# Re-timing the expert-gather dot jobs against the scatter quarters, top-k units and value stream

A Trainium2 kernel in raw Bass, reviewed for correctness before it was run.

## The reference

~~~python
import jax, jax.numpy as jnp
from jax import lax
import numpy as np
D_MODEL = 1024
BATCH = 1
SEQ = 1024
DEPTH = 1
DEC_BATCH = 8
DEC_SEQ = 8
PAST_LEN = 8192
PAGE_SIZE = 128
RET_HEADS = 8
RET_DK = 64
RET_DV = D_MODEL // RET_HEADS
RET_CHUNK = 128
ROPE_BASE = 10000.0
LRU_WIDTH = D_MODEL
LRU_BLOCKS = 16
LRU_BW = LRU_WIDTH // LRU_BLOCKS
CONV_W = 4
LRU_C = 8.0
PEER_HEADS = 8
PEER_NKEYS = 128
PEER_N = PEER_NKEYS * PEER_NKEYS
PEER_DKEY = 256
PEER_HALF = PEER_DKEY // 2
PEER_TOPK = 16
PEER_BLOCK = 128
Q_W = RET_HEADS * RET_DK
V_W = RET_HEADS * RET_DV
IN_WIDTH = 2 * Q_W + 2 * V_W + 2 * LRU_WIDTH + 2 * D_MODEL
EPS = 1e-6
kernel_name = "hybrid_retention_rglru_peer_adaln_step"
F32 = jnp.float32
def rmsnorm(x, w):
    xf = x.astype(F32)
    y = xf * lax.rsqrt(jnp.mean(xf * xf, axis=-1, keepdims=True) + EPS)
    return (y * w.astype(F32)).astype(x.dtype)
def rope(t, pos):
    half = t.shape[-1] // 2
    inv = jnp.power(ROPE_BASE, -jnp.arange(half, dtype=F32) / half)
    ang = pos.astype(F32)[:, None] * inv[None, :]
    cos = jnp.cos(ang)[None, :, None, :]
    sin = jnp.sin(ang)[None, :, None, :]
    t1 = t[..., :half].astype(F32)
    t2 = t[..., half:].astype(F32)
    return jnp.concatenate([t1 * cos - t2 * sin, t1 * sin + t2 * cos], axis=-1)
def retention(q, k, v, S0):
    B, L, H, _ = q.shape
    dv = v.shape[-1]
    C = RET_CHUNK if L % RET_CHUNK == 0 else L
    nc = L // C
    log_g = jnp.log1p(-jnp.exp2(-5.0 - jnp.arange(H, dtype=F32)))
    idx = jnp.arange(C, dtype=F32)
    diff = idx[:, None] - idx[None, :]
    mask = jnp.where(diff[None] >= 0, jnp.exp(jnp.maximum(diff, 0.0)[None] * log_g[:, None, None]), 0.0)
    xi = jnp.exp((idx[:, None] + 1.0) * log_g[None, :])
    zeta = jnp.exp((C - 1.0 - idx[:, None]) * log_g[None, :])
    g_chunk = jnp.exp(C * log_g)
    def to_chunks(t):
        return t.astype(F32).reshape(B, nc, C, H, t.shape[-1]).transpose(1, 0, 2, 3, 4)
    def step(S, inp):
        qc, kc, vc = inp
        scores = jnp.einsum('bnhd,bmhd->bhnm', qc, kc) * mask
        o = (jnp.einsum('bhnm,bmhv->bnhv', scores, vc)
             + jnp.einsum('bnhd,bhdv->bnhv', qc, S) * xi[None, :, :, None])
        S = S * g_chunk[None, :, None, None] + jnp.einsum('bmhd,bmhv->bhdv', kc * zeta[None, :, :, None], vc)
        return S, o
    S, o = lax.scan(step, S0.astype(F32), (to_chunks(q), to_chunks(k), to_chunks(v)))
    o = o.transpose(1, 0, 2, 3, 4).reshape(B, L, H, dv)
    return o, S
def head_groupnorm(o, w):
    B, L = o.shape[:2]
    mean = jnp.mean(o, axis=-1, keepdims=True)
    var = jnp.mean(jnp.square(o - mean), axis=-1, keepdims=True)
    y = (o - mean) * lax.rsqrt(var + EPS)
    return y.reshape(B, L, -1) * w.astype(F32)
def causal_conv(x, buf, w, b):
    L = x.shape[1]
    xp = jnp.concatenate([buf.astype(x.dtype), x], axis=1)
    y = b + sum(xp[:, j:j + L] * w[j] for j in range(CONV_W))
    return y, xp[:, L:]
def rg_lru(xl, h0, w_a, b_a, w_x, b_x, lam):
    B, L, W = xl.shape
    xb = xl.reshape(B, L, LRU_BLOCKS, LRU_BW)
    r = jax.nn.sigmoid(jnp.einsum('blnd,nde->blne', xb, w_a).reshape(B, L, W) + b_a)
    i = jax.nn.sigmoid(jnp.einsum('blnd,nde->blne', xb, w_x).reshape(B, L, W) + b_x)
    log_a = (-LRU_C * jax.nn.softplus(-lam.astype(F32))) * r.astype(F32)
    a = jnp.exp(log_a)
    mult = jnp.sqrt(-jnp.expm1(2.0 * log_a))
    bterm = mult * (i * xl).astype(F32)
    bterm = bterm.at[:, 0].add(a[:, 0] * h0.astype(F32))
    def combine(e1, e2):
        a1, b1 = e1
        a2, b2 = e2
        return a1 * a2, a2 * b1 + b2
    _, h = lax.associative_scan(combine, (a, bterm), axis=1)
    return h.astype(xl.dtype), h[:, -1]
def peer(x, w_q, k1, k2, u_tab, v_tab):
    B, L, D = x.shape
    T = B * L
    xf = x.reshape(T, D)
    q = (xf @ w_q).reshape(T, PEER_HEADS, PEER_DKEY)
    s1 = jnp.einsum('thd,nd->thn', q[..., :PEER_HALF], k1).astype(F32)
    s2 = jnp.einsum('thd,nd->thn', q[..., PEER_HALF:], k2).astype(F32)
    v1, i1 = lax.top_k(s1, PEER_TOPK)
    v2, i2 = lax.top_k(s2, PEER_TOPK)
    cand = (v1[..., :, None] + v2[..., None, :]).reshape(T, PEER_HEADS, PEER_TOPK * PEER_TOPK)
    sc, pidx = lax.top_k(cand, PEER_TOPK)
    e1 = jnp.take_along_axis(i1, pidx // PEER_TOPK, axis=-1)
    e2 = jnp.take_along_axis(i2, pidx % PEER_TOPK, axis=-1)
    n_sel = PEER_HEADS * PEER_TOPK
    expert = (e1 * PEER_NKEYS + e2).reshape(T, n_sel)
    g = jax.nn.softmax(sc, axis=-1).reshape(T, n_sel).astype(x.dtype)
    n_blk = -(-T // PEER_BLOCK)
    pad = n_blk * PEER_BLOCK - T
    if pad > 0:
        xf = jnp.pad(xf, ((0, pad), (0, 0)))
        expert = jnp.pad(expert, ((0, pad), (0, 0)))
        g = jnp.pad(g, ((0, pad), (0, 0)))
    def blk(args):
        xb, eb, gb = args
        act = jax.nn.gelu(jnp.einsum('td,tkd->tk', xb, u_tab[eb]))
        return jnp.einsum('tk,tkd->td', gb * act, v_tab[eb])
    out = lax.map(blk, (xf.reshape(n_blk, PEER_BLOCK, D),
                        expert.reshape(n_blk, PEER_BLOCK, n_sel),
                        g.reshape(n_blk, PEER_BLOCK, n_sel)))
    return out.reshape(n_blk * PEER_BLOCK, D)[:T].reshape(B, L, D)
def layer(x, c, S0, h0, conv0, pos_offset, w_ada, b_ada, norm1_w, w_in, ret_gn_w, conv_w, conv_b,
          lru_wa, lru_ba, lru_wx, lru_bx, lru_lambda, w_out, norm2_w, peer_wq, peer_k1, peer_k2,
          peer_u, peer_v):
    B, L, _ = x.shape
    mod = jax.nn.silu(c) @ w_ada + b_ada
    sh1, sc1, g1, sh2, sc2, g2 = jnp.split(mod[:, None, :], 6, axis=-1)
    hn = rmsnorm(x, norm1_w) * (1.0 + sc1) + sh1
    proj = hn @ w_in
    widths = [Q_W, Q_W, V_W, V_W, LRU_WIDTH, LRU_WIDTH, D_MODEL, D_MODEL]
    points, acc = [], 0
    for wdt in widths[:-1]:
        acc += wdt
        points.append(acc)
    q, k, v, g_ret, x_lru, g_lru, gate_a, gate_b = jnp.split(proj, points, axis=-1)
    pos = jnp.arange(L, dtype=jnp.int32) + pos_offset
    q = rope(q.reshape(B, L, RET_HEADS, RET_DK), pos)
    k = rope(k.reshape(B, L, RET_HEADS, RET_DK), pos) * (RET_DK ** -0.5)
    o, S = retention(q, k, v.reshape(B, L, RET_HEADS, RET_DV), S0)
    ret_out = jax.nn.silu(g_ret) * head_groupnorm(o, ret_gn_w).astype(x.dtype)
    xl, conv_new = causal_conv(x_lru, conv0, conv_w, conv_b)
    hseq, h_last = rg_lru(xl, h0, lru_wa, lru_ba, lru_wx, lru_bx, lru_lambda)
    lru_out = hseq * jax.nn.gelu(g_lru)
    merged = jax.nn.sigmoid(gate_a) * ret_out + jax.nn.sigmoid(gate_b) * lru_out
    x = x + g1 * (merged @ w_out)
    hn2 = rmsnorm(x, norm2_w) * (1.0 + sc2) + sh2
    x = x + g2 * peer(hn2, peer_wq, peer_k1, peer_k2, peer_u, peer_v)
    return x, S, h_last, conv_new
def run_group(x, c, S0, h0, conv0, pos_offset, layer_weights, final_norm_w):
    Ss, hs, cs = [], [], []
    for l in range(DEPTH):
        x, S, h, cb = layer(x, c, S0[l], h0[l], conv0[l], pos_offset, *[w[l] for w in layer_weights])
        Ss.append(S.astype(x.dtype))
        hs.append(h.astype(x.dtype))
        cs.append(cb.astype(x.dtype))
    return rmsnorm(x, final_norm_w), jnp.stack(Ss), jnp.stack(hs), jnp.stack(cs)
def setup_inputs(seed: int = 0) -> dict:
    key = jax.random.key(seed)
    ks = jax.random.split(key, 32)
    nrm = lambda k, shape, s: jax.random.normal(k, shape, F32) * s
    gain = lambda k, shape: 1.0 + 0.05 * jax.random.normal(k, shape, F32)
    a0 = jax.random.uniform(ks[17], (DEPTH, LRU_WIDTH), F32, minval=0.9, maxval=0.999)
    return {
        "x_prompt": nrm(ks[0], (BATCH, SEQ, D_MODEL), 1.0),
        "x_sample": nrm(ks[1], (DEC_BATCH, DEC_SEQ, D_MODEL), 1.0),
        "c_prompt": nrm(ks[2], (BATCH, D_MODEL), 1.0),
        "c_sample": nrm(ks[3], (DEC_BATCH, D_MODEL), 1.0),
        "state_ret": nrm(ks[4], (DEPTH, DEC_BATCH, RET_HEADS, RET_DK, RET_DV), 0.5),
        "state_lru": nrm(ks[5], (DEPTH, DEC_BATCH, LRU_WIDTH), 0.5),
        "state_conv": nrm(ks[6], (DEPTH, DEC_BATCH, CONV_W - 1, LRU_WIDTH), 1.0),
        "w_ada": nrm(ks[7], (DEPTH, D_MODEL, 6 * D_MODEL), 0.5 * D_MODEL ** -0.5),
        "b_ada": nrm(ks[8], (DEPTH, 6 * D_MODEL), 0.01),
        "norm1_w": gain(ks[9], (DEPTH, D_MODEL)),
        "w_in": nrm(ks[10], (DEPTH, D_MODEL, IN_WIDTH), D_MODEL ** -0.5),
        "ret_gn_w": gain(ks[11], (DEPTH, V_W)),
        "conv_w": nrm(ks[12], (DEPTH, CONV_W, LRU_WIDTH), CONV_W ** -0.5),
        "conv_b": nrm(ks[13], (DEPTH, LRU_WIDTH), 0.01),
        "lru_wa": nrm(ks[14], (DEPTH, LRU_BLOCKS, LRU_BW, LRU_BW), LRU_BW ** -0.5),
        "lru_ba": nrm(ks[15], (DEPTH, LRU_WIDTH), 0.01),
        "lru_wx": nrm(ks[16], (DEPTH, LRU_BLOCKS, LRU_BW, LRU_BW), LRU_BW ** -0.5),
        "lru_bx": nrm(ks[18], (DEPTH, LRU_WIDTH), 0.01),
        "lru_lambda": jnp.log(a0) - jnp.log1p(-a0),
        "w_out": nrm(ks[19], (DEPTH, D_MODEL, D_MODEL), D_MODEL ** -0.5),
        "norm2_w": gain(ks[20], (DEPTH, D_MODEL)),
        "peer_wq": nrm(ks[21], (DEPTH, D_MODEL, PEER_HEADS * PEER_DKEY), D_MODEL ** -0.5),
        "peer_k1": nrm(ks[22], (DEPTH, PEER_NKEYS, PEER_HALF), PEER_HALF ** -0.5),
        "peer_k2": nrm(ks[23], (DEPTH, PEER_NKEYS, PEER_HALF), PEER_HALF ** -0.5),
        "peer_u": nrm(ks[24], (DEPTH, PEER_N, D_MODEL), D_MODEL ** -0.5),
        "peer_v": nrm(ks[25], (DEPTH, PEER_N, D_MODEL), 1.0),
        "final_norm_w": gain(ks[26], (D_MODEL,)),
    }
def reference(x_prompt, x_sample, c_prompt, c_sample, state_ret, state_lru, state_conv, w_ada, b_ada,
              norm1_w, w_in, ret_gn_w, conv_w, conv_b, lru_wa, lru_ba, lru_wx, lru_bx, lru_lambda,
              w_out, norm2_w, peer_wq, peer_k1, peer_k2, peer_u, peer_v, final_norm_w):
    layer_weights = (w_ada, b_ada, norm1_w, w_in, ret_gn_w, conv_w, conv_b, lru_wa, lru_ba, lru_wx,
                     lru_bx, lru_lambda, w_out, norm2_w, peer_wq, peer_k1, peer_k2, peer_u, peer_v)
    dt = x_prompt.dtype
    S0_p = jnp.zeros((DEPTH, BATCH, RET_HEADS, RET_DK, RET_DV), dt)
    h0_p = jnp.zeros((DEPTH, BATCH, LRU_WIDTH), dt)
    conv0_p = jnp.zeros((DEPTH, BATCH, CONV_W - 1, LRU_WIDTH), dt)
    y_prompt, ret_prompt, lru_prompt, conv_prompt = run_group(
        x_prompt, c_prompt, S0_p, h0_p, conv0_p, 0, layer_weights, final_norm_w)
    y_sample, ret_sample, lru_sample, conv_sample = run_group(
        x_sample, c_sample, state_ret, state_lru, state_conv, PAST_LEN, layer_weights, final_norm_w)
    return (y_prompt, y_sample, ret_prompt, lru_prompt, conv_prompt, ret_sample, lru_sample, conv_sample)
_drawn_inputs = setup_inputs
def setup_inputs(seed=0):
    import zlib
    import numpy as np
    out = dict(_drawn_inputs(seed))
    spreads = {}
    factors = {'ret_gn_w': 3.738, 'lru_ba': 24.815, 'lru_bx': 8.0}
    for name, (base, spread) in spreads.items():
        noise = np.random.default_rng([zlib.crc32(name.encode()), seed]).standard_normal(out[name].shape)
        drawn = base * np.exp(spread * noise) if base else spread * noise
        out[name] = __import__('jax').numpy.asarray(drawn.astype(out[name].dtype))
    for name, factor in factors.items():
        out[name] = (out[name] * factor).astype(out[name].dtype)
    return out
~~~

## The kernel before

This version passed the check below.

Parts that the change does not touch are left out, as marked.

~~~python
import math
from contextlib import ExitStack
import numpy as np
import concourse.bass as bass
from concourse import mybir
F32 = mybir.dt.float32
U32 = mybir.dt.uint32
BF16 = mybir.dt.bfloat16
ALU = mybir.AluOpType
ACT = mybir.ActivationFunctionType
AX = mybir.AxisListType.X
P = 128
D = 1024
KC = D // P
SEQ = 1024
NB, NS = 8, 8
TS = NB * NS
T = SEQ + TS
NT = SEQ // P + 1
TPAD = NT * P
H = 8
DK = 64
CONV = 4
HIST = CONV - 1
FIRST = 2 * P
LATER = SEQ - FIRST
TA = FIRST + TS
CW = DK + DK + P
TOPK = 16
NKEY = 128
EPS = 1e-6
PAST = 8192
CUT = LATER // 2
BANK = 512
STAIRS = ((0, 1, 16, 0), (1, 1, 8, 16), (2, 2, 5, 24), (4, 4, 3, 34), (8, 8, 1, 46))
NCAND = 54
ID_STEP = 2 * NKEY * NKEY
ADA_W = 512
ADA_CH = ADA_W // P
COLS = 4
ROWS = 32 * (COLS - 1) + 1 + NB
NSLAB = 6 * D // ADA_W
EARLY = (2, 3, 0, 1)
NMOD = 6 * KC
SH1, SC1, G1, SH2, SC2, G2 = 0, 8, 16, 24, 32, 40
V_N1, V_N2, V_GN, V_CB, V_CW, V_BA, V_BX, V_LAM, V_FN, NVEC = 0, 1, 2, 3, 4, 8, 9, 10, 11, 12
LOW = -3.0e38
GT = 2 * P
NGRP = SEQ // GT
SG = 0
XG = ((0, GT + TS), (GT + TS, GT), (2 * GT + TS, GT), (3 * GT + TS, GT))
PW = 2 * NKEY
HK = NKEY // 2
VB, SB, VD = 4, 4, 6
QB = P // SB
TURN_AT = 8
EB = 4
NSU = H // 2
NUNIT = NGRP * H + NSU
NDG = NGRP - 1
SAMPLE = NT - 1
NPIECE = 16
LOW_K = 3
LINKS = 13
TKU = 17
FIRST_Q, LAST_Q = -2, 4 * NDG - 3
TILES = (0, SAMPLE) + tuple(range(1, NT - 1))
SLOTS = 14
ORDER = (0, 1, 8, 2, 3, 4, 5, 6, 7)
def width(t):
    return TS if t == SAMPLE else P
def job_starts():
    at, dot0, sum0 = 0, {}, {}
    for t in TILES:
        dot0[t] = at
        at += width(t)
        if t == 1:
            sum0[SAMPLE] = at
            at += width(SAMPLE)
    for t in (NT - 3, NT - 2):
        sum0[t] = at
        at += width(t)
    return dot0, sum0, at
DOT0, SUM0, NJOB = job_starts()
TAIL = DOT0[NT - 2] + P // 2
SUM6, SUM7 = SUM0[NT - 3], SUM0[NT - 2]
WIDE, VW = TAIL + 24, 11
PE_FROM, NDIAG = SUM6 + P // 2, 4
HALF_B, END_B = 160, 350
def on_pe(n):
    return n >= PE_FROM and (n - SUM6) % 3 == 2
def pe_jobs(lo, hi):
    return [n for n in range(lo, hi) if on_pe(n)]
def pe_before(n):
    return len(pe_jobs(PE_FROM, n))
def row_slot(n):
    return n % VD if n < WIDE else (n - WIDE) % VW
def row_uses():
    last, uses = {}, []
    for n in range(NJOB):
        before = last.get(row_slot(n))
        uses.append((1 if before is None else uses[before][0] + 1, before))
        last[row_slot(n)] = n
    return uses
ROW_USES = row_uses()
def stages():
    q = DOT0[2]
    rows = [("p", 0, 0, 0, 4, 4), ("y", 0, 12, 4, 5, 12), ("m", 12, HALF_B, 5, H + NSU, SLOTS * H // 2),
            ("n", HALF_B, END_B, 12, 12, SLOTS * H // 2), ("z", END_B, q, 12, 12, 2 * KC),
            ("r", q, q, 12, 14, 16), ("s", q, q, 14, 15, 8)]
    cuts = [q, q + 28, q + 56] + [q + P + 64 * i for i in range(10)]
    units = [15, 17, 20, 21, 23, 25, 27, 29, 31, 33, 36, 36, 36]
    for n, i in enumerate(range(FIRST_Q, LAST_Q + 1)):
        rows.append((i, cuts[n], cuts[n + 1], units[n], units[n + 1], QB))
    assert cuts[-1] == TAIL
    return rows
def steps(row):
    _, n0, n1, m0, m1, count = row
    first, pieces = int(m0 * NPIECE), int((m1 - m0) * NPIECE)
    for j in range(count):
        yield (range(first + pieces * j // count, first + pieces * (j + 1) // count),
               range(n0 + (n1 - n0) * j // count, n0 + (n1 - n0) * (j + 1) // count))
def placed():
    done, read = [], []
    for row in stages():
        for pieces, cols in steps(row):
            for x in pieces:
                if x % NPIECE == NPIECE - 1:
                    done.append(cols.start)
                if x % NPIECE == 9:
                    read.append(cols.start)
    return done, read
def tables():
    t = np.zeros((TPAD,), np.float32)
    t[:SEQ] = np.arange(SEQ)
    t[SEQ:T] = PAST + np.arange(TS) % NS
    half = DK // 2
    inv = np.power(np.float32(10000.0), -np.arange(half, dtype=np.float32) / np.float32(half)).astype(np.float32)
    ang = (t[:, None] * inv[None]).astype(np.float32).astype(np.float64)
    cos, sin = np.cos(ang), np.sin(ang)
    rope_c = np.concatenate([cos, cos], 1).reshape(NT, P, DK)[list(ORDER)].transpose(1, 0, 2)
    rope_s = np.concatenate([-sin, sin], 1).reshape(NT, P, DK)[list(ORDER)].transpose(1, 0, 2)
    lg = np.log1p(-np.exp2(-5.0 - np.arange(H)))
    n = np.arange(P)
    diff = n[None, :] - n[:, None]
    mask = np.where(diff[None] >= 0, np.exp(np.maximum(diff, 0)[None] * lg[:, None, None]), 0.0)
    m = np.arange(TS)
    sdiff = m[None, :] - m[:, None]
    same = (m[None, :] // NS == m[:, None] // NS) & (sdiff >= 0)
    smask = np.where(same[None], np.exp(np.maximum(sdiff, 0)[None] * lg[:, None, None]), 0.0)
    xi = np.exp((n[None, :] + 1.0) * lg[:, None])
    scale = DK ** -0.5
    zeta = np.exp((P - 1.0 - n[:, None]) * lg[None]) * scale
    szeta = np.exp((NS - 1.0 - (m % NS)[:, None, None]) * lg[None, :, None]) * scale
    szeta = szeta * (m[:, None, None] // NS == np.arange(NB)[None, None, :])
    gch = np.stack([np.exp(P * lg), np.exp(NS * lg)])
    place = np.stack([np.arange(TOPK), np.arange(TOPK)])
    for i0, ni, nj, p0 in STAIRS:
        place[0, i0:i0 + ni] = p0 + nj * np.arange(ni)
    place = place * ID_STEP
    c = {
        "rope_c": rope_c, "rope_s": rope_s,
        "dmask": mask.transpose(1, 0, 2), "smask": smask.transpose(1, 0, 2),
        "xi": np.broadcast_to(xi[None], (DK, H, P)),
        "zeta": zeta, "szeta": szeta,
        "gch": np.broadcast_to(gch[None], (P, 2, H)),
        "ident": np.eye(P),
        "iota": np.broadcast_to(np.arange(P)[None], (P, P)),
        "place": np.broadcast_to(place[None], (P, 2, TOPK)),
    }
    return {k: np.ascontiguousarray(v, dtype=np.float32) for k, v in c.items()}
class Half:
    def __init__(self, sample):
        self.sample = sample
        self.base = 0 if sample else H
        self.n = FIRST if sample else LATER
        self.nt = self.n // P
        self.cols = TA if sample else LATER
        self.tiles = self.nt + 1 if sample else self.nt
        self.rope0 = 0 if sample else FIRST // P + 1
        self.quads = ((0, 2),) if sample else ((0, 4), (4, 6))
        self.low, self.high = ((0, 2), (2, 3)) if sample else self.quads
        self.slices = ((0, TA),) if sample else ((0, CUT), (CUT, LATER))
        self.nst, self.nvar = (10, 1) if sample else (10, 2)
        self.st0, self.sf0, self.sd0 = (0, 0, 0) if sample else (11 * H, 10 * H, H)
        self.so0, self.so = (0, 32) if sample else (32 * H, 16)
        self.lead = 0 if sample else 1
class Chain:
    def __init__(self, eng, sem):
        self.eng, self.sem, self.base, self.k, self.off = eng, sem, 0, 0, None
    def __call__(self, ins):
        self.k += 1
        ins.then_inc(self.sem, 1)
        at = self.base + self.k
        self.eng.wait_ge(self.sem, at if self.off is None else self.off + at)
    def loop(self, i, per):
        self.flat()
        self.off, self.per = i * per, per
    def end(self, n):
        assert self.k == self.per, f"{self.k} links in the loop's body"
        self.base, self.k, self.off = self.base + n * self.per, 0, None
    def flat(self):
        self.base, self.k = self.base + self.k, 0
def program(nc, I, O, S):
    ctx = ExitStack()
    def sem(name):
        return ctx.enter_context(nc.semaphore(name))
    def sb(c, name, shape, dt=F32):
        return c.enter_context(nc.sbuf_tensor(name, shape, dt))
    def bc(ap, axis, shape):
        return ap.unsqueeze(axis).broadcast_to(shape)
    def pslice(z, bank, n):
        return bank[:, n * BANK:n * BANK + z.slices[n][1] - z.slices[n][0]]
    def evac(z, out, bank, func, **kw):
        if z.sample:
            return nc.scalar.activation(out, bank[:, 0:TA], func, **kw)
        two = bank[:, :].rearrange("p (n c) -> p n c", c=BANK)[:, :, 0:CUT]
        return nc.scalar.activation(out.rearrange("p (n c) -> p n c", c=CUT), two, func, **kw)
    hold_sem = sem("hold")
    def hold(eng):
        eng.sem_inc(hold_sem, 1)
    with ctx:
        vacc = ctx.enter_context(nc.psum_tensor("vacc", [P, KC, GT], F32))
        scat = [ctx.enter_context(nc.psum_tensor(f"scat{i}", [P, 512], F32)) for i in range(2)]
        tps = ctx.enter_context(nc.psum_tensor("tps", [P, 512], F32))
        nps = ctx.enter_context(nc.psum_tensor("nps", [P, 512], F32))
# ... lines 227 to 232 left out
        W = sb(ctx, "W", [P, NKEY, GT])
        flat = W[:, :, :].rearrange("p e t -> p (e t)")
        def carve(home, lo, shape):
# ... lines 236 to 240 left out
            return ap.rearrange(f"p ({' '.join(names)}) -> p {' '.join(names)}", **dict(zip(names[1:], shape[2:])))
        bump, top = [0], [NKEY * GT]
        def early_tile(shape):
            lo, n = bump[0], math.prod(shape[1:])
# ... lines 245 to 254 left out
        rows = sb(ctx, "rows", [P, VD, D])
        vbuf = sb(ctx, "vbuf", [P, VB, D])
        htok = sb(ctx, "htok", [P, 2, D])
        eidx = sb(ctx, "eidx", [P, 2, 2, P], U32)
# ... lines 259 to 268 left out
        gsum = sb(ctx, "gsum", [P, 2 * H])
        iota4 = sb(ctx, "iota4", [P, NKEY, 2], BF16)
        oh2 = sb(ctx, "oh2", [P, 2, SB, NKEY], BF16)
        oh1 = sb(ctx, "oh1", [P, EB, SB // 2, HK, 2], BF16)
        oh1w = sb(ctx, "oh1w", [P, 2, 3, SB // 2, HK, 2], BF16)
# ... lines 274 to 293 left out
        after_wo = bump[0]
        bump[0] = NKEY * GT - 3520
        top_wo = bump[0]
        rope_c, rope_s = early_tile([P, NT, DK]), early_tile([P, NT, DK])
# ... lines 298 to 505 left out
        def half_tiles(z):
# ... lines 507 to 524 left out
            else:
                assert bump[0] <= top_wo - 2 * NKEY
                z.rt = carve(flat, wo_rest, [P, nt, 2, DK])
                z.xr = carve(scr_, 0, [P, HIST + z.n])
# ... lines 529 to 540 left out
        XW = KC * (GT + TS)
        hn0, x0 = at_wo(9 * D, [P, KC, GT + TS]), at_wo(9 * D + XW, [P, KC, GT + TS])
        hn2T = [hn0, carve(flat, KC * GT, [P, KC, GT]), hn0, carve(flat, top_wo, [P, KC, GT])]
        x2T = [x0, carve(flat, 0, [P, KC, GT]), x0, at_wo(6 * D, [P, KC, GT])]
        keys = carve(flat, top_wo - 2 * NKEY, [P, 2, NKEY])
        assert 9 * D + 2 * XW + after_wo <= top_wo - 2 * NKEY
        mg_in, mg_first = [sem(f"mg_in{i}") for i in range(2)], sem("mg_first")
        o2_ready = sem("o2_ready")
# ... lines 549 to 1061 left out
        with nc.Block() as block:
# ... lines 1063 to 1091 left out
            def _(v):
# ... lines 1093 to 1105 left out
                with v.Fori(0, H) as f:
                    dl_.loop(f, LINKS)
                    mix_vector(v, zA, f, lambda: None)
                dl_.end(H)
                v.wait_ge(st_free, zA.nst * H)
                v.tensor_copy(g1T[:, :, :], modT[:, G1:G1 + KC, :])
# ... lines 1112 to 1142 left out
        def by_vector(n):
            return n - pe_before(n)
        h_in, v_in = [sem("h_in0"), sem("h_in1")], [sem(f"v_in{i}") for i in range(VB)]
        used, v_used, gelu_ready, tr4_ready, picks_ready, oh_ready, sc_ps, w_evac, vacc_ready, ev_ready = (sem("s4_" + n) for n in (
            "used", "v_used", "gelu_ready", "tr4_ready", "picks_ready", "oh_ready", "sc_ps", "w_evac", "vacc_ready", "ev_ready"))
# ... lines 1148 to 1150 left out
        TURNED, ADDED, SQUARED, SUMMED, ROOTED, SCALED = range(1, 7)
# ... lines 1152 to 1157 left out
            return (i - FIRST_Q) * QB
        def quarter_place(i):
            return i % 2, 1 if i >= 0 and i % 4 < 2 else 0
        def unit(m):
            if m < H:
                return 0, m, 2
            if m < H + NSU:
                return NGRP, m - H, 1
            g, h = divmod(m - NSU, H)
            return g, h, 2
        def unit_at(g, h):
            return h if g == 0 else H + h if g == NGRP else g * H + NSU + h
        def picks_slot(g):
            return 1 if g == NGRP else g % 2
        def direct(m):
            return H + NSU <= m < H + NSU + 2
        def spilled(m):
            return m - H if m < H + NSU else m - H - 2
        def softmax_at(g):
            return 0 if g == 0 else 1 if g == NGRP else g + 1
        def tile_at(t):
            return TILES.index(t)
        def job(n):
            for t in TILES:
                if DOT0[t] <= n < DOT0[t] + width(t):
                    return "dot", t, n - DOT0[t]
            for t in SUM0:
                if SUM0[t] <= n < SUM0[t] + width(t):
                    return "sum", t, n - SUM0[t]
        def picks_of(t):
            return (1, 0) if t == SAMPLE else ((t // 2) % 2, t % 2)
        def x2_end(g):
            return 8 * (g + 1) + (1 if g >= SG else 0)
        def x2_begin(g):
            return 8 * g + (1 if g > SG else 0)
        def turn_bank(g, t):
            return vflat[:, 0:D] if g > 1 else vflat[:, t * D:(t + 1) * D]
        first_scat = [vflat[:, (2 + h) * BANK:(2 + h) * BANK + SB * HK] for h in range(2)]
        def turns(g, t):
            return 2 * g + t + (1 if g > SG else 0)
        HN_OUT = {2: 48, 3: 16, 4: 64, 5: 32, 6: 80, 7: 48, 8: 32}
        with nc.Block() as block:
            @block.sync
            def _(sp):
                def wq_load(j):
                    if j >= 4:
                        sp.wait_ge(q_ps, j - 3)
                    sp.dma_start(wq[j % 4][:, :, :].rearrange("p k n -> p (k n)"), I["wq"][j % (2 * H)]).then_inc(wq_in[j % 4], 16)
                def x2_store(g):
                    c0, n = XG[g]
                    sp.wait_ge(x2_ready, x2_end(g))
                    sp.dma_start(S["x2"][:, :, c0:c0 + n].rearrange("k p t -> p k t"), x2T[g][:, :, 0:n]).then_inc(x2_out, 16)
                def h_load(t):
                    sp.wait_ge(hn_out[t % 2], HN_OUT[t])
                    home = (t + 1) % 2
                    if t == 3:
                        sp.wait_ge(sum_out, 16)
                    else:
                        sp.wait_ge(used, SUM0[SAMPLE] if t == 2 else DOT0[t - 1])
                    sp.dma_start(htok[:, home, :], S["hn2"][t]).then_inc(h_in[home], 16)
                def v_stream(g, lo, hi):
                    with sp.Fori(lo, hi) as i:
                        for s in range(VB):
                            sp.wait_ge(v_used, g * NKEY + i * VB + (s + 1))
                            sp.dma_start(vbuf[:, s, :], I["peer_v"][bass.ds((i * VB + s) * P, P), :]).then_inc(v_in[s], 16)
                def x3_load(g):
                    c0 = XG[g][0]
                    sp.dma_start(x3[:, :, :], S["x2"][:, :, c0:c0 + GT].rearrange("k p t -> p k t")).then_inc(x2g_in, 16)
                def y_store(g):
                    sp.wait_ge(y_ready, g + 1)
                    sp.dma_start(O["y"][:, :, g * GT:(g + 1) * GT].rearrange("k p t -> p k t"), x3[:, :, :]).then_inc(y_out, 16)
                sp.dma_start(keys[:, :, :], I["keys"]).then_inc(small_in, 16)
                for j in range(3):
                    wq_load(j)
                sp.wait_ge(o2_ready, x2_end(0))
                wq_load(3)
                x2_store(0)
                for j in range(6):
                    w_in_load(sp, 0, j)
                sp.wait_ge(wab_clear, 1)
                wab_load(sp, 0)
                for j in range(4, 16):
                    wq_load(j)
                sp.wait_ge(q_ps, 16)
                sp.wait_ge(tr_ready, 3)
                sp.wait_ge(s_ps, H + NSU)
                sp.wait_ge(x2_out, 16)
                carry_load(sp, 0)
                with sp.Fori(0, H - 1) as f:
                    mix_sync(sp, zB, f, False)
                mix_sync(sp, zB, H - 1, True)
                sp.dma_start(O["conv"], convo[:, :, :]).then_inc(lo_out, 16)
                sp.dma_start(O["lru"], lruo[:, :, :]).then_inc(lo_out, 16)
                sp.wait_ge(st_out, 32 + 48 * H)
                sp.wait_ge(mg_out, 16 + 32 * H)
                mg_load(sp, 2, H - 1, H, mg_in[0])
                for j in range(16, 20):
                    wq_load(j)
                sp.wait_ge(o2_ready, x2_end(1))
                x_load(sp, 2)
                mg_load(sp, 3, 0, H, mg_in[1])
                x2_store(1)
                x_load(sp, 3)
                x2_store(2)
                x2_store(3)
                for j in range(20, 36):
                    wq_load(j)
                h_load(2)
                for j in range(36, 64):
                    wq_load(j)
                for u in range(2):
                    sp.wait_ge(hn_out[u], HN_OUT[6 + u])
                sp.wait_ge(x2_out, 16 * NGRP)
                x3_load(0)
                sp.wait_ge(tk, (H + NSU - 1) * TKU + 10)
                cut, end = 5 * NKEY // VB // 8, NKEY // VB
                sp.wait_ge(acc_ready, 1)
                sp.dma_start(S["sums"], acc[SAMPLE]).then_inc(sum_out, 16)
                for g in range(NDG):
                    h_load(2 * g + 3)
                    v_stream(g, 0, cut)
                    if g < NDG - 1:
                        h_load(2 * g + 4)
                    else:
                        sp.wait_ge(idx_ready, NUNIT)
                        sp.dma_start(spare, S["sums"]).then_inc(sum_out, 16)
                        sp.dma_start(xs, S["x2"][:, :, FIRST:TA].rearrange("k p t -> p k t")).then_inc(xs_in, 16)
                    if g:
                        v_stream(g, cut, end - 5)
                        y_store(g - 1)
                        v_stream(g, end - 5, end - 2)
                        sp.wait_ge(y_out, g * 16)
                        x3_load(g)
                        v_stream(g, end - 2, end)
                    else:
                        v_stream(g, cut, end)
                sp.wait_ge(sample_step, SCALED)
                sp.dma_start(O["y"][:, :, SEQ:T].rearrange("k p t -> p k t"), xs).then_inc(xs_in, 16)
                y_store(NDG - 1)
                sp.wait_ge(y_out, NDG * 16)
                x3_load(NDG)
                sp.wait_ge(y_ready, NDG + 1)
                sp.dma_start(O["y"][:, :, NDG * GT:NDG * GT + P].rearrange("k p t -> p k t"), x3[:, :, 0:P]).then_inc(y_out, 16)
                for n in range(2):
                    ks = slice(n * KC // 2, (n + 1) * KC // 2)
                    sp.wait_ge(y_ready, NDG + 2 + n)
                    sp.dma_start(O["y"][ks, :, NDG * GT + P:SEQ].rearrange("k p t -> p k t"), x3[:, ks, P:GT]).then_inc(y_out, 16)
                sp.wait_ge(y_out, 16 * NDG + 48)
                sp.wait_ge(xs_in, 32)
            @block.gpsimd
            def _(g):
                def gather(n):
                    s = row_slot(n)
                    kind, t, col = job(n)
                    slot, u = picks_of(t)
                    if kind == "dot" and col % TOPK == 0 and (t == SAMPLE or t % 2 == 0):
                        g.wait_ge(idx_ready, unit_at(NGRP if t == SAMPLE else t // 2, col // TOPK) + 1)
                    if kind == "sum" and t == SAMPLE and col == 0:
                        g.wait_ge(sidx_ready, 1)
                    if n == WIDE:
                        g.wait_ge(v_used, (NDG - 1) * NKEY + VB + HK)
                    before = ROW_USES[n][1]
                    if before is not None and on_pe(before):
                        g.wait_ge(dg_used, DG0 + pe_before(before) + 1)
                    elif before is not None:
                        g.wait_ge(used, by_vector(before) + 1)
                    hold(g)
                    table = I["peer_u"] if kind == "dot" else I["peer_v"]
                    picked = sidx[:, col:col + 1] if kind == "sum" and t == SAMPLE else eidx[:, slot, u, col:col + 1]
                    g.indirect_dma_start(row_of[s], None, table[:, :], bass.IndirectOffsetOnAxis(ap=picked, axis=0)).then_inc(landed[s], 16)
                def reload(m):
                    at, n = spilled(m), unit(m)[2] * PW
                    g.wait_ge(tk, (m - 2) * TKU + 10)
                    g.wait_ge(sp_out[at % 2], 16 * (at // 2 + 1))
                    g.dma_start(scr[:, m % 2, 0:n], S["sc"][at][:, 0:n]).then_inc(sc_in[m % 2], 16)
                def sample_scores():
                    g.wait_ge(tk, TKU + 10)
                    for u in range(2):
                        g.wait_ge(sp_out[u], 16 * (NSU // 2))
                    g.dma_start(ssc, S["sc"][0:NSU, :, 0:PW].rearrange("j p n -> p j n")).then_inc(ssc_in, 16)
                def sample_rows():
                    g.wait_ge(hn_out[0], HN_OUT[SAMPLE])
                    g.wait_ge(used, DOT0[SAMPLE])
                    g.dma_start(htok[:, 0, :], S["hn2"][SAMPLE]).then_inc(hs_in, 16)
                def reload_at(m):
                    return min(read[m - 2] + 8, done[m - 1] + 1)
                for n in range(NJOB):
                    gather(n)
                    if n == 20:
                        sample_scores()
                    if n == DOT0[SAMPLE] + VD - 2:
                        sample_rows()
                    for m in range(1, NUNIT):
                        if m + 1 >= H + NSU + 2 and m + 1 < NUNIT and n == reload_at(m + 1):
                            reload(m + 1)
            @block.vector
            def _(v):
                dl_(v.tensor_copy(iota4[:, :, :], bc(iota[:, :], 2, [P, NKEY, 2])))
                v.sem_inc(sc_ps, 2)
                def residual(g, between=None):
                    x = x2T[g]
                    v.wait_ge(x_in[g % 2], 16 * (g // 2 + 2))
                    for m in range(KC):
                        v.wait_ge(o2_ready, x2_begin(g) + 2 * (m // 2) + 2)
                        v.scalar_tensor_tensor(x[:, m, 0:GT], vacc[:, m, :], g1T[:, m, 0:1], x[:, m, 0:GT], ALU.mult, ALU.add).then_inc(x2_ready, 1)
                        if between is not None:
                            between()
                    if g == SG:
                        shp = [P, KC, NB, NS]
                        v.wait_ge(o2_ready, x2_end(g))
                        dl_(v.tensor_tensor(tmp2.rearrange("p k (b t) -> p k b t", t=NS), scat[0][:, :].rearrange("p (k b t) -> p k b t", k=KC, t=NS),
                                            bc(g1T[:, :, 1:1 + NB], 3, shp), ALU.mult))
                        v.tensor_tensor(x[:, :, GT:], x[:, :, GT:], tmp2, ALU.add).then_inc(x2_ready, 1)
                def scale(g):
                    x, o, n = x2T[g], hn2T[g], XG[g][1]
                    v.wait_ge(sd2, g + 1)
                    dl_(v.reciprocal(rstd2[:, 0:n], rstd2[:, 0:n]))
                    for k in range(KC):
                        v.scalar_tensor_tensor(o[:, k, 0:GT], x[:, k, 0:GT], gain2[:, k, 0:1], rstd2[:, 0:GT], ALU.mult, ALU.mult).then_inc(scaled2, 1)
                        if g == SG and k == 0:
                            shp = [P, KC, NB, NS]
                            t4, o4 = tmp2.rearrange("p k (b t) -> p k b t", t=NS), o[:, :, GT:].rearrange("p k (b t) -> p k b t", t=NS)
                            dl_(v.tensor_tensor(tmp2, x[:, :, GT:], bc(rstd2[:, GT:], 1, [P, KC, TS]), ALU.mult))
                            dl_(v.tensor_tensor(t4, t4, bc(gain2[:, :, 1:1 + NB], 3, shp), ALU.mult))
                            v.tensor_tensor(o4, t4, bc(sh2T[:, :, 1:1 + NB], 3, shp), ALU.add).then_inc(scaled2, 1)
                def pairs():
                    x, y = (tvf[:, u, :, :, :].rearrange("p w t k -> p (w t) k") for u in range(2))
                    for i0, ni, nj, p0 in STAIRS:
                        shp = [P, 4, ni, nj]
                        o = ccid[:, :, :, p0:p0 + ni * nj].rearrange("p w t (i j) -> p (w t) i j", j=nj)
                        ins = v.tensor_tensor(o, bc(x[:, :, i0:i0 + ni], 3, shp), bc(y[:, :, 0:nj], 2, shp), ALU.add)
# ... lines 1389 to 1406 left out
                def piece(x):
# ... lines 1408 to 1410 left out
                    src = sc0[:, h, :] if G == 0 else ssc[:, h, :] if G == NGRP else scr[:, m % 2, :]
                    src = src.rearrange("p (t u n) -> p t u n", u=2, n=NKEY)
                    vals = gw[:, picks_slot(G), :, h, :]
                    if p < 10:
# ... lines 1415 to 1438 left out
                    elif p == 10:
                        v.wait_ge(tk, at + 10)
                        v.scalar_tensor_tensor(tvf[:, 0, 1, :, :], ti[:, 0, :, :], float(NKEY), bc(place[:, 0, :], 1, [P, 2, TOPK]), ALU.mult, ALU.add)
                        dl_(v.tensor_tensor(tvf[:, 1, 1, :, :], ti[:, 1, :, :], bc(place[:, 1, :], 1, [P, 2, TOPK]), ALU.add))
                        pairs().then_inc(tk, 1)
# ... lines 1444 to 1510 left out
                def picks_low(t):
# ... lines 1512 to 1514 left out
                    v.tensor_scalar(n[0], e, 7, None, ALU.logical_shift_right)
                    dl_(v.tensor_scalar(n[1], e, NKEY - 1, None, ALU.bitwise_and))
                    for w in range(2):
                        v.tensor_copy(ef[:, w, :], n[w])
# ... lines 1519 to 1570 left out
                def finish(g):
                    v.wait_ge(v_used, g * NKEY + (NKEY + VB))
                    v.wait_ge(x2g_in, 16 * (g + 1))
                    for k in range(KC):
# ... lines 1575 to 1663 left out
                for row in plan[7:]:
# ... lines 1665 to 1669 left out
                    if i >= 0 and q == 2:
                        tile_picks(2 * g + 3)
                        if g:
                            norm(g - 1)
                for n in range(TAIL, NJOB):
                    do_job(n)
                    if n == TAIL + 6:
                        norm(NDG - 2)
                    if n == TAIL + 24:
                        v.tensor_tensor(sel, ident[:, 0:TS], ident[:, TS:P], ALU.add).then_inc(acc_ready, 1)
                    if n == SUM0[NT - 3] + 32:
# ... lines 1681 to 1700 left out
            def _(act):
# ... lines 1702 to 1765 left out
                def gelu(t):
                    n, d = width(t), dots_of(t)
                    act.wait_ge(used, DOT0[t] + n)
                    act.activation(d[:, 0:n], d[:, 0:n], ACT.Gelu_apprx_tanh).then_inc(gelu_ready, 1)
                def hot2(b0, u, i, q):
                    b, h = b0 + i * VB + q, q % 2
                    act.wait_ge(sc_ps, b + 1)
                    act.wait_ge(oh2_ready, b + 1)
                    for n in range(SB):
                        k = i * (VB * SB) + (u * P + q * SB + n)
                        ins = act.activation(oh2[:, h, n, :], iota[:, :], ACT.Abs, bias=e2s[:, bass.ds(k, 1)], scale=-1.0)
                    ins.then_inc(abs_ready, 1)
                    act.wait_ge(abs_ready, b + 1)
                    act.activation(oh2[:, h, :, :], oh2[:, h, :, :], ACT.Relu, bias=ones[:, 0:1], scale=-1.0).then_inc(oh2_ready, 1)
                def evacuate(b0, u, half, i, q, banks=scat):
                    act.wait_ge(sc_ps, b0 + i * VB + (q + 3))
                    act.activation(W[:, half * HK:(half + 1) * HK, bass.ds(i * (VB * SB) + (u * P + q * SB), SB)],
                                   banks[q % 2][:, 0:SB * HK].rearrange("p (t e) -> p e t", t=SB), ACT.Copy).then_inc(w_evac, 1)
                def quarter(i, between=None):
# ... lines 1785 to 1789 left out
                    hold(act)
                    n = QB // VB
                    for q in range(2):
                        hot2(b0, u, 0, q)
                    for lo, hi in ((0, n // 2), (n // 2, n - 1)):
                        with act.Fori(lo, hi) as k:
                            for q in range(VB):
                                evacuate(b0, u, half, k, q)
                                hot2(b0, u, k, q + 2)
                        if lo == 0 and between is not None:
                            between()
                    for q in range(VB):
                        evacuate(b0, u, half, n - 1, q)
                        if q < 2:
# ... lines 1804 to 1926 left out
            def _(pe):
                pe.sem_inc(v_used, VB)
                mixed_high(pe, zA, 0)
                def mixed(g):
# ... lines 1931 to 1953 left out
                def scores(m):
                    G, h, nt = unit(m)
                    pe.wait_ge(s_ready, m)
                    if G < NGRP:
                        pe.wait_ge(small_in, 272)
                        pe.wait_ge(qh_ready, 2 * (G * H + h) + 2)
                        for t in range(nt):
                            for u in range(2):
                                lo = t * PW + u * NKEY
                                mm = pe.matmul(tps[:, lo:lo + NKEY], qh[u][:, t * P:(t + 1) * P], keys[:, u, :], start=True, stop=True)
                    else:
                        for u in range(2):
                            lo = (h % 2) * PW + u * NKEY
                            mm = pe.matmul(tps[:, lo:lo + NKEY], qs[:, u, h, :, :].rearrange("p w t -> p (w t)"), keys[:, u, :], start=True, stop=True)
                    mm.then_inc(s_ps, 1)
                def turned(g, t):
# ... lines 1970 to 2000 left out
                def quarter(i4, scattering, inside=None):
                    g, q4 = divmod(i4, 4)
                    def block_steps(i, clear):
                        for s in range(VB):
                            pe.wait_ge(v_in[s], g * (16 * NKEY // VB) + i * 16 + (q4 * (16 * QB // VB) + 16))
                            e1 = slice(s, s + 1) if clear else bass.ds(i * VB + (q4 * QB + s), 1)
                            for k in range(KC):
                                if clear and s == 0 and g and k % 2 == 0:
# ... lines 2009 to 2012 left out
                            if scattering:
                                batch(batch0(i4) + i * VB + s, s)
                    lo = 0
                    if q4 == 0:
                        block_steps(0, True)
                        lo = 1
                    if inside is not None:
                        hold(pe)
                        with pe.Fori(lo, TURN_AT // VB) as i:
                            block_steps(i, False)
                        lo = TURN_AT // VB
                        inside()
                    hold(pe)
                    with pe.Fori(lo, QB // VB) as i:
                        block_steps(i, False)
                def tile_turn(e):
# ... lines 2029 to 2143 left out
OUTS = {
# ... lines 2145 to 2147 left out
SCRATCH = {"mga": (KC, P, TA), "mgb": (KC, P, LATER), "st": (H, DK, P), "x2": (KC, P, T), "hn2": (NT, P, D), "sc": (NUNIT - H, P, 2 * PW), "sums": (P, D)}
def kernel(**inputs):
# ... lines 2150 to 2157 left out
    w = a["w_in"][0]
    cuts = [w[:, i * 64:(i + 1) * 64] for i in range(16)]
    rest = [[w[:, 1024 + g * 1024 + f * P:1024 + g * 1024 + (f + 1) * P] for f in range(KC)] for g in range(6)]
    v_, g_ret, x_lru, g_lru, gate_a, gate_b = rest
    w_in = np.stack([np.concatenate([cuts[f], cuts[8 + f], v_[f], x_lru[f], g_lru[f], g_ret[f], gate_a[f], gate_b[f]], axis=1) for f in range(KC)])
    vecs = np.concatenate([a["norm1_w"], a["norm2_w"], a["ret_gn_w"], a["conv_b"], a["conv_w"][0], a["lru_ba"], a["lru_bx"], a["lru_lambda"],
                           a["final_norm_w"].reshape(1, D)])
# ... lines 2165 to 2177 left out
    I = {k: nc.dram_tensor(f"in_{k}", v.shape, F32, kind="ExternalInput").ap() for k, v in arrays.items()}
    O = {k: nc.dram_tensor(f"out_{k}", s, F32, kind="ExternalOutput").ap() for k, s in OUTS.items()}
    S = {k: nc.dram_tensor(f"scratch_{k}", s, F32, kind="Internal").ap() for k, s in SCRATCH.items()}
# ... lines 2181 to 2190 left out
~~~

## The change

The change lets the gathered dot jobs of each token tile run 40 jobs (`AHEAD`) ahead of the scatter quarters that consume their gelu'd results, so that a quarter's picks no longer wait on dots that have only just finished. `TAIL` and the quarter cuts move later by 40 jobs, and the two lead-in quarters and the "s" stage are spread over jobs 384 to 480. On the sync queue the second `h_load` of each group moves from five eighths to three eighths of the value stream, so the token rows arrive before the earlier dots need them.

~~~diff
--- before.py
+++ after.py
@@ -81,9 +81,10 @@
         sum0[t] = at
         at += width(t)
     return dot0, sum0, at
 DOT0, SUM0, NJOB = job_starts()
-TAIL = DOT0[NT - 2] + P // 2
+AHEAD = 40
+TAIL = DOT0[NT - 2] + P // 2 + AHEAD
 SUM6, SUM7 = SUM0[NT - 3], SUM0[NT - 2]
 WIDE, VW = TAIL + 24, 11
 PE_FROM, NDIAG = SUM6 + P // 2, 4
 HALF_B, END_B = 160, 350
@@ -106,10 +107,10 @@
 def stages():
     q = DOT0[2]
     rows = [("p", 0, 0, 0, 4, 4), ("y", 0, 12, 4, 5, 12), ("m", 12, HALF_B, 5, H + NSU, SLOTS * H // 2),
             ("n", HALF_B, END_B, 12, 12, SLOTS * H // 2), ("z", END_B, q, 12, 12, 2 * KC),
-            ("r", q, q, 12, 14, 16), ("s", q, q, 14, 15, 8)]
-    cuts = [q, q + 28, q + 56] + [q + P + 64 * i for i in range(10)]
+            ("r", q, q, 12, 14, 16), ("s", q, q + 8, 14, 15, 8)]
+    cuts = [q + 8, q + 44, q + 96] + [q + P + AHEAD + 64 * i for i in range(10)]
     units = [15, 17, 20, 21, 23, 25, 27, 29, 31, 33, 36, 36, 36]
     for n, i in enumerate(range(FIRST_Q, LAST_Q + 1)):
         rows.append((i, cuts[n], cuts[n + 1], units[n], units[n + 1], QB))
     assert cuts[-1] == TAIL
@@ -1269,9 +1270,9 @@
                     sp.wait_ge(hn_out[u], HN_OUT[6 + u])
                 sp.wait_ge(x2_out, 16 * NGRP)
                 x3_load(0)
                 sp.wait_ge(tk, (H + NSU - 1) * TKU + 10)
-                cut, end = 5 * NKEY // VB // 8, NKEY // VB
+                cut, end = 3 * NKEY // VB // 8, NKEY // VB
                 sp.wait_ge(acc_ready, 1)
                 sp.dma_start(S["sums"], acc[SAMPLE]).then_inc(sum_out, 16)
                 for g in range(NDG):
                     h_load(2 * g + 3)
~~~

## The check

The check is the build for the chip, then a run in the instruction-level simulator with its race detector on. The run must end, and the outputs must be finite and agree with the reference within bounds. The ways it can end:

A. it passes
B. a data race: two accesses to the same memory (SBUF, PSUM or DRAM) that nothing orders, a PSUM bank conflict among them
C. a semaphore race: a wait that different increments can meet, or an increment or clear that is not ordered with a wait and can change what the wait sees
D. deadlock or hang: instructions wait on each other for ever, whether the build finds the cycle, the simulator stops, or the run times out
E. NaN or inf turns up in an output or on the way
F. wrong values: finite, but they differ from the reference by more than the check allows
G. a read of memory that was never written or still holds another tile's data, or an access out of bounds
H. the build refuses the kernel: no space, an operand or instruction that the hardware rules do not allow, or a check of the builder such as low-precision accumulation
I. the chip stops the program with an error

## The review, before the run

**Job map.** `job_starts()` gives DOT0 = 0 (tile 0), 128 (sample), 192 (tile 1), then 384, 512, 640, 768, 896, 1024 for tiles 2 to 7. SUM6 = 1152 and NJOB = 1408. `TAIL` goes from 1088 to 1128, and `WIDE` from 1112 to 1152. The new cuts are 392, 428, 480, 552, 616, 680, 744, 808, 872, 936, 1000, 1064, 1128. There are 13 of them, and `assert cuts[-1] == TAIL` holds. The `units` list is unchanged.

**Least trusted: top-k units against the dots that use their indices.** `gather(n)` on GpSimd runs `g.wait_ge(idx_ready, unit_at(..., col // TOPK) + 1)` at each 16th column of an even tile. A head h of group 1, 2 or 3 needs unit `g * H + NSU + h`. VectorE produces units through `piece(x)`, interleaved with its own jobs by `steps(row)`. VectorE must therefore finish a unit before the dot job that needs it, in its own program order.

- Tile 2 (units 12 to 19, needed at 384 + 16h): 12 to 14 finish in rows "r" and "s". Unit 15 finishes near 408 (needed 432), 16 near 426 (448), 17 near 444 (464), 18 near 462 (480), 19 near 478 (496). Safe.
- Tile 6 (units 28 to 35, needed at 896 + 16h): done near 806, 838, 870, 902, 934, 956, 978, 998. The last is needed at 1008. Safe with a slack of 10.
- Tile 4 (units 20 to 27, needed at 640 + 16h): done near 549, 582, 614, 646, 678, 710, then 742 for unit 26 and 774 for unit 27. They are needed at 736 and 752. Both are late.

Unit 27 leaves no doubt. Row i = 4 covers jobs 744 to 808 and units 27 to 29, one piece and two jobs per step. Job 752 falls in step 4, when only pieces 0 to 4 of unit 27 have been placed, and p == 10 is where the candidate pairs are still being formed. GpSimd holds at `gather(752)` for `idx_ready >= 28`. VectorE would hold at job 752 for the row that gather brings, and the remaining pieces of unit 27 sit behind it.

Unit 26 may stop it sooner. Job 736 falls in step 28 of row i = 3, with pieces 13 to 15 of unit 26 still to come. The Trainium skill page "Trainium Architecture — The Big Picture" says each engine has its own stream and they meet only through semaphores, so nothing breaks this cycle. With the old cuts, unit 26 finished near 702 and unit 27 near 734, slacks of 34 and 18. The shift of 40 exceeds both.

**Token rows.** `cut` becomes 12. `h_load(4)` is issued after 48 value rows, in quarter 1 near job 584. It waits for `used >= 512` and is needed at 640. `h_load(6)` comes near 840, needed at 896. The old `cut` of 20 would have fallen only just before 640 and 896, so this edit is right. `h_load(5)` and `h_load(7)` are issued near 736 and 992, before 768 and 1024. The `htok` half is guarded by `used >= DOT0[t - 1]`.

**Score reloads.** `reload_at` is recomputed from `placed()`. The wait on `tk` for unit m - 2 is met before the gather at `read[m - 2] + 8` can proceed. Safe by itself.

**Row slots.** `ROW_USES` follows the new `WIDE`, and reuse waits on `used` or `dg_used`. The first wide gather waits for `v_used` 324, which is half of group 2; quarter 9 still ends 24 jobs earlier. Safe.

**Index slots.** Unit 28 writes slot 1 after job 774, and tile 3's gathers landed by 640. Safe.

**Tail.** `sel` is now built after job 1152, the first sum job of tile 6. Its consumers are not shown. Operand shapes and arithmetic are untouched, so numerics are a small risk. The handling of "s", which now carries eight jobs, is also not shown; skipping them would stall the `used` count too.

Chances: A 5%, B 2%, C 1%, D 85%, E 1%, F 2%, G 1%, H 3%, I 0%.

Forecast: D

## The result

The version deadlocked.

~~~text
DeadlockException: Deadlock detected!
simulate(): machine quiescent with 11 timeline(s) still parked — deadlock:
  core 0 I-14385: parked on SemWait { wait: SyncWait { sync_type: semaphore, id: 210, ant_name: Some("landed4"), wait_mode: sem_ge_imm, wait_value: Some(1968), wait_reg: None }, receive_overhead_ns: 7 }
  core 0 I-14387: parked on DeviceAcquire { device: Engine { engine: DVE, component: WAIT_STAGE }, role: OTHER, parts: DeviceParts { mask: 65535, mode: 0 } }
  core 0 I-14389: parked on DeviceAcquire { device: Engine { engine: DVE, component: WAIT_STAGE }, role: OTHER, parts: DeviceParts { mask: 65535, mode: 0 } }
  core 0 I-14391: parked on DeviceAcquire { device: Engine { engine: DVE, component: WAIT_STAGE }, role: OTHER, parts: DeviceParts { mask: 65535, mode: 0 } }
  core 0 I-20276: parked on SemWait { wait: SyncWait { sync_type: semaphore, id: 229, ant_name: Some("s4_sc_ps"), wait_mode: sem_ge_imm, wait_value: Some(192), wait_reg: None }, receive_overhead_ns: 8 }
  core 0 I-20278: parked on DeviceAcquire { device: Engine { engine: Activation, component: WAIT_STAGE }, role: OTHER, parts: DeviceParts { mask: 65535, mode: 0 } }
  core 0 I-26990: parked on SemWait { wait: SyncWait { sync_type: semaphore, id: 228, ant_name: Some("s4_oh_ready"), wait_mode: sem_ge_reg, wait_value: None, wait_reg: Some("PE_tmp_26955") }, receive_overhead_ns: 12 }
  core 0 I-29347: parked on SemWait { wait: SyncWait { sync_type: semaphore, id: 224, ant_name: Some("s4_v_used"), wait_mode: sem_ge_reg, wait_value: None, wait_reg: Some("SP_tmp_1865") }, receive_overhead_ns: 0 }
  core 0 I-30606: parked on DeviceAcquire { device: Engine { engine: DVE, component: WAIT_STAGE }, role: OTHER, parts: DeviceParts { mask: 65535, mode: 0 } }
  core 0 I-30607: parked on DeviceAcquire { device: Engine { engine: DVE, component: WAIT_STAGE }, role: OTHER, parts: DeviceParts { mask: 65535, mode: 0 } }
  core 0 I-6061: parked on SemWait { wait: SyncWait { sync_type: semaphore, id: 203, ant_name: Some("idx_ready"), wait_mode: sem_ge_imm, wait_value: Some(27), wait_reg: None }, receive_overhead_ns: 8 }
  Core 0: PL waits for DVE, DVE waits for PL.
  The program has branches, so an instruction said to be still to come may never run.
  Core 0: PL is stuck at I-6061 (EventSemaphore, just before kernel.py:1328): idx_ready (Sem203) is 26 and must be >= 27. DVE I-14411 (TensorReduce, kernel.py:1395) would add 1, but comes 20 instructions after I-14385, where DVE is stuck; 9 more instructions would add to it.
[cut]
~~~

## The repair

A later version passed the same check. Against the failing version:

~~~diff
--- before.py
+++ after.py
@@ -76,19 +76,19 @@
         at += width(t)
         if t == 1:
             sum0[SAMPLE] = at
             at += width(SAMPLE)
     for t in (NT - 3, NT - 2):
         sum0[t] = at
         at += width(t)
     return dot0, sum0, at
 DOT0, SUM0, NJOB = job_starts()
-AHEAD = 40
+AHEAD = 20
 TAIL = DOT0[NT - 2] + P // 2 + AHEAD
 SUM6, SUM7 = SUM0[NT - 3], SUM0[NT - 2]
 WIDE, VW = TAIL + 24, 11
 PE_FROM, NDIAG = SUM6 + P // 2, 4
 HALF_B, END_B = 160, 350
 def on_pe(n):
     return n >= PE_FROM and (n - SUM6) % 3 == 2
 def pe_jobs(lo, hi):
     return [n for n in range(lo, hi) if on_pe(n)]
@@ -102,21 +102,21 @@
         before = last.get(row_slot(n))
         uses.append((1 if before is None else uses[before][0] + 1, before))
         last[row_slot(n)] = n
     return uses
 ROW_USES = row_uses()
 def stages():
     q = DOT0[2]
     rows = [("p", 0, 0, 0, 4, 4), ("y", 0, 12, 4, 5, 12), ("m", 12, HALF_B, 5, H + NSU, SLOTS * H // 2),
             ("n", HALF_B, END_B, 12, 12, SLOTS * H // 2), ("z", END_B, q, 12, 12, 2 * KC),
-            ("r", q, q, 12, 14, 16), ("s", q, q + 8, 14, 15, 8)]
-    cuts = [q + 8, q + 44, q + 96] + [q + P + AHEAD + 64 * i for i in range(10)]
-    units = [15, 17, 20, 21, 23, 25, 27, 29, 31, 33, 36, 36, 36]
+            ("r", q, q, 12, 14, 16), ("s", q, q + 4, 14, 15, 8)]
+    cuts = [q + 4, q + 36, q + 76] + [q + P + AHEAD + 64 * i for i in range(10)]
+    units = [15, 17, 19.5, 21.5, 23.5, 25.5, 27.625, 29.625, 31.75, 33.875, 36, 36, 36]
     for n, i in enumerate(range(FIRST_Q, LAST_Q + 1)):
         rows.append((i, cuts[n], cuts[n + 1], units[n], units[n + 1], QB))
     assert cuts[-1] == TAIL
     return rows
 def steps(row):
     _, n0, n1, m0, m1, count = row
     first, pieces = int(m0 * NPIECE), int((m1 - m0) * NPIECE)
     for j in range(count):
         yield (range(first + pieces * j // count, first + pieces * (j + 1) // count),
~~~

## Which parts matter

Each of these was run through the same check:

- only the part of the repair at lines 85 to 85 (from `AHEAD = 40`) of the failing version: deadlocked, as before
- only the part of the repair at lines 111 to 113 (from `("r", q, q, 12, 14, 16), ("s", q, q + 8, 14, 15, 8)]`) of the failing version: deadlocked, as before

## Why

**The fault.** `AHEAD = 40` reaches the quarter cuts through `cuts = [q + 8, q + 44, q + 96] + [q + P + AHEAD + 64 * i for i in range(10)]`. The `units` list, which spreads the top-k units over the same rows, kept its values. Every unit from row i = 1 on therefore finishes 40 dot jobs later on VectorE. The jobs that need those indices keep their numbers, because they come from `DOT0`.

**The arithmetic.**
- Row i = 3 is the sixth quarter row: jobs 680 to 744, units 25 to 27, 32 steps of one piece and two jobs. Unit 26's last piece falls in step 31, which starts at job 742.
- Tile 4 starts at job 640. Its head 6 starts at job 736 and needs unit `2 * H + NSU + 6` = 26.
- Before the change the same piece fell at job 702. The slack of 34 became minus 6.

**The two waits.** On GpSimd, `gather(736)` first executes `g.wait_ge(idx_ready, unit_at(...) + 1)`, which is `idx_ready >= 27`. Only afterwards does it issue the `indirect_dma_start` that raises `landed[s]`. Here s = 736 % 6 = 4, and job 736 is use 123 of that slot, so its landing brings `landed4` to 123 * 16 = 1968.

On VectorE, I-14385 waits for `landed4 >= 1968`. I-14411, which would raise `idx_ready` from 26 to 27, stands 20 instructions later. VectorE thus waits for a gather that GpSimd will not issue until a later VectorE instruction has run. These are the values and the order that the tool printed. The other parked engines do not appear in the cycle it names.

**A second late unit.** Unit 27 finished at 774 against 752. It is never reached in this run, but it decides the repair.

**The repair, counted.** Job at which the last piece is placed:

| Version | unit 26 (needed 736) | unit 27 (needed 752) |
|---|---|---|
| failing | 742 | 774 |
| `AHEAD = 20` only | 722 | 754 |
| `stages()` lines only | 724 | 754 |
| both | 704 | 734 |

Either part alone rescues unit 26 but leaves unit 27 two jobs late, which agrees with both part runs deadlocking. Their messages are not printed, so the stall at 752 is a count. Together the parts give unit 27 a slack of 18, the same as before the change. This cures the fault: the increment again precedes the dependent job in VectorE's order.

**Within the `stages()` part.** By count, the `units` entries do the work, by moving 25 and 27 to 25.5 and 27.625 around row i = 3. The new "s" end and the first three cuts concern tile 2 and where row i = 0 starts. Tile 2's units were already in time in the failing version (unit 19 near 478 against 496). `AHEAD = 20` with only the `units` line changed would be a smaller repair by count (unit 19 at 491, unit 27 at 734), not run.

`cut = 3 * NKEY // VB // 8` is untouched by the repair and has nothing to do with the fault.

**Not settled.** The line that raises `idx_ready`, which the tool places at kernel.py:1395, is left out. That the raise belongs to the last piece is read from `placed()`. It agrees with the part runs, which by count miss by two jobs. The tool's 20 instructions cannot be checked against it, because `do_job` and the later pieces are left out too.

## On a chip

A chip would hang as well. By the Trainium skill's "Debugging Trainium Hangs", an unsatisfiable set of semaphore waits is a usual cause of a kernel-level hang, and here the cycle follows from the program order of two engines, so no timing avoids it. No chip run is shown.

## The review in hindsight

The forecast was right, and so was the cause. The deciding step was to list, for each tile, the job at which a unit finishes against the job at which `gather` demands it: "then 742 for unit 26 and 774 for unit 27. They are needed at 736 and 752. Both are late." The line "slacks of 34 and 18. The shift of 40 exceeds both" then explains why the earlier version ran.

One point could have been sharper. The review put its certainty on the later stall ("Unit 27 leaves no doubt") and wrote "Unit 26 may stop it sooner". Its own count left "pieces 13 to 15 of unit 26 still to come" at job 736, and `placed()` marks a unit done at `x % NPIECE == NPIECE - 1`. Both engines reach 736 before 752, so if the raise belongs to the last piece, unit 26 is the first stall, as the tool reports. The raising line was left out, so the hedge was fair. Carrying the slot arithmetic one step further (736 % 6 = 4, use 123) would also have given the parked `landed4` value of 1968.

Clearing the moved `cut` as a correct edit agrees with the repair, which keeps it.

## What to carry to other kernels

When one engine's instruction stream interleaves producing work with jobs that wait on another engine, tabulate for each produced item the position where it is posted and the position of the first job that needs it. A shift applied to one schedule and not to the other eats the slack directly: here a shift of 40 met slacks of 34 and 18. After repairing the first late item, recheck the next ones, since both partial repairs here cleared the first by count and still deadlocked.
